# A change to a kernel

A Trainium2 kernel in Tile. Each change is traced through the code before it is run; then its result is given, and at the end why.

## The inputs

From the reference program:

~~~python
D_MODEL = 1024
BATCH = 1
SEQ = 1024
DEPTH = 1
N_MIXERS = 4
MIX_WIDTH = 256
HEAD_DIM = 64
N_HEADS = 4
NORM_EPS = 1e-6
NEG_INF = -1e30
GDN_CONV = 4
GDN_CHUNK = 64
SG_CHUNK = 128
SG_GROUPS = 4
SG_GROUP_DIM = MIX_WIDTH // SG_GROUPS
RWKV_DECAY_RANK = 64
RWKV_A_RANK = 64
RWKV_GN_EPS = 64e-5
RW_WIDTH = 3 * MIX_WIDTH + RWKV_DECAY_RANK + RWKV_A_RANK
NSA_KV_DIM = HEAD_DIM
NSA_CMP_LEN = 32
NSA_CMP_STRIDE = 16
NSA_CMP_RATIO = NSA_CMP_LEN // NSA_CMP_STRIDE
NSA_CMP_HIDDEN = 64
NSA_SEL_BLOCK = 64
NSA_N_SEL = 8
NSA_FORCE_BONUS = 1e4
NSA_WINDOW = 256
NSA_Q_BLOCK = 128
NSA_SEL_Q_BLOCK = 64
IN_SPLITS = (
    3 * MIX_WIDTH,
    N_HEADS,
    N_HEADS,
    MIX_WIDTH,
    MIX_WIDTH,
    MIX_WIDTH,
    MIX_WIDTH,
    RW_WIDTH,
    MIX_WIDTH,
    MIX_WIDTH,
    6 * NSA_KV_DIM,
    3 * N_HEADS,
    MIX_WIDTH,
    N_MIXERS * D_MODEL,
)
IN_OFFSETS = tuple(sum(IN_SPLITS[: i + 1]) for i in range(len(IN_SPLITS) - 1))
D_IN = sum(IN_SPLITS)
~~~

The reference program's inputs, by name, type and shape:

~~~text
x: float32 [1, 1024, 1024]
norm_gain: float32 [1, 1024]
w_in: float32 [1, 1024, 7956]
gdn_conv: float32 [1, 4, 768]
gdn_a_log: float32 [1, 4]
gdn_dt_bias: float32 [1, 4]
gdn_norm: float32 [1, 64]
sg_ln_gain: float32 [1, 256]
sg_ln_bias: float32 [1, 256]
sg_w_s: float32 [1, 4, 128, 128]
sg_b_s: float32 [1, 4, 128]
rw_mu: float32 [1, 896]
rw_w_up: float32 [1, 64, 256]
rw_w0: float32 [1, 256]
rw_a_up: float32 [1, 64, 256]
rw_a0: float32 [1, 256]
rw_k_k: float32 [1, 256]
rw_k_a: float32 [1, 256]
rw_r_k: float32 [1, 4, 64]
rw_gn_gain: float32 [1, 256]
rw_gn_bias: float32 [1, 256]
nsa_cmp_pos: float32 [1, 2, 32, 64]
nsa_cmp_w1: float32 [1, 2, 2048, 64]
nsa_cmp_w2: float32 [1, 2, 64, 64]
w_branch: float32 [1, 4, 256, 1024]
w_out: float32 [1, 1024, 1024]
final_gain: float32 [1024]
~~~

## The kernel

This version passes the check below. Parts that the changes do not touch are left out, as marked.

~~~python
import math
from contextlib import ExitStack
import numpy as np
import concourse.bacc as bacc
import concourse.bass as bass
import concourse.tile as tile
from concourse import mybir
from concourse.bass_utils import run_bass_kernel_spmd
F32 = mybir.dt.float32
F32R = mybir.dt.float32r
AF = mybir.ActivationFunctionType
OP = mybir.AluOpType
AX = mybir.AxisListType
PSUM = bass.MemoryType.PSUM
DRAM = bass.MemoryType.DRAM
T = 1024
D = 1024
KT = 8
KAPPA = math.exp(-0.5)
class Ctx:
    pass
def col_minus_row(G, t):
    G.nc.gpsimd.iota(t, pattern=[[1, 128]], base=0, channel_multiplier=-1, allow_small_or_imprecise_dtypes=True)
def setup(tc, ctx):
    G = Ctx()
    G.tc, G.nc, G.ctx = tc, tc.nc, ctx
    nc = tc.nc
    G.const = ctx.enter_context(tc.tile_pool(name="const", bufs=1))
    G.ps = ctx.enter_context(tc.tile_pool(name="ps", bufs=1, space=PSUM))
    G.dram = ctx.enter_context(tc.tile_pool(name="dr", bufs=1, space=DRAM))
    c = G.const
    G.ident = c.tile([128, 128], F32, name="ident")
    col_minus_row(G, G.ident)
    nc.vector.tensor_scalar(G.ident, G.ident, 0.0, None, op0=OP.is_equal)
    rel32 = c.tile([128, 32], F32, name="rel32")
    for h in range(4):
        nc.gpsimd.iota(rel32[32 * h:32 * h + 32], pattern=[[1, 32]], base=0, channel_multiplier=-1,
                       allow_small_or_imprecise_dtypes=True)
    G.maskS = c.tile([128, 32], F32, name="maskS")
    nc.vector.tensor_scalar(G.maskS, rel32, 0.0, None, op0=OP.is_gt)
    G.maskI = c.tile([128, 32], F32, name="maskI")
    nc.vector.tensor_scalar(G.maskI, rel32, 0.0, None, op0=OP.is_ge)
    inv0 = c.tile([128, 8, 32], F32, name="inv0")
# ... lines 44 to 47 left out
    G.inv0 = inv0
    G.mhalf = c.tile([128, 8], F32, name="mhalf")
    nc.vector.memset(G.mhalf, -0.5)
    G.phalf = c.tile([128, 8], F32, name="phalf")
    nc.vector.memset(G.phalf, 0.5)
    G.blk = c.tile([128, 128], F32, name="blk")
# ... lines 54 to 56 left out
    G.hsel = c.tile([128, 2, 2, 8], F32, name="hsel")
# ... lines 58 to 63 left out
def bank(G, name="m", bufs=2):
    return G.ps.tile([128, 512], F32, name=name, bufs=bufs)
def sbank(G):
    return bank(G, "sc", 3)
def pl(ap):
    return ap.rearrange("p (h i) -> p h i", h=2)
def unit_lower_inverse(G, pool, src, dst):
    nc = G.nc
    L = pool.tile([128, 32, 32], F32, name="invL")
    for c in range(4):
        nc.sync.dma_start(L[32 * c:32 * c + 32], src)
    nc.gpsimd.memset(L.rearrange("p c i -> p (c i)")[:, 0::33], 1.0)
    X = pool.tile([128, 8, 32], F32, name="invX")
    nc.scalar.copy(X, G.inv0)
    pr = pool.tile([128, 8, 32], F32, name="invP")
    for i in range(1, 32):
        j = i + 1
        nc.vector.tensor_mul(pr[:, :, :j], X[:, :, :j], L[:, None, :j, i].to_broadcast([128, 8, j]))
        nc.vector.tensor_reduce(X[:, :, i], pr[:, :, :j], axis=AX.X, op=OP.add)
    for c in range(4):
        nc.sync.dma_start(dst[:, 8 * c:8 * c + 8], X[32 * c:32 * c + 32])
def to_channels(G, pool, yo, name):
    nc = G.nc
    pt = sbank(G)
    ptv = pt.rearrange("q (m t) -> q m t", m=4)
    for m in range(4):
        nc.tensor.transpose(ptv[:, m], yo[:, 2 * m:2 * m + 2, :].rearrange("q n e -> q (n e)"), G.ident)
    yc = pool.tile([128, 2, 256], F32, name=name)
    src = pt.rearrange("q (m p h i) -> q h p m i", m=4, p=2, h=2)
    for n2 in range(2):
        for h in range(2):
            dst = yc[64 * h:64 * h + 64].rearrange("q p (m n i) -> q n p m i", m=4, n=2)[:, n2]
            nc.scalar.copy(dst, src[64 * n2:64 * n2 + 64, h])
    return yc
def rwkv(G, src, zs, y, up, cols):
    tc, nc = G.tc, G.nc
    with tc.tile_pool(name="rw", bufs=1) as P:
        prm = P.tile([128, 21], F32, name="rwp")
        nc.sync.dma_start(prm, cols)
        upt = P.tile([128, 256], F32, name="upt")
        nc.sync.dma_start(upt, up)
        mu, kk_, rk_ = prm[:, 0:7], prm[:, 11:13], prm[:, 15:17]
        omu = P.tile([128, 7], F32, name="omu")
        nc.vector.tensor_scalar(omu, mu, -1.0, 1.0, op0=OP.mult, op1=OP.add)
        hw = P.tile([128, 4], F32, name="hw")
        nc.vector.tensor_scalar(hw, prm[:, 7:11], 0.5, None, op0=OP.mult)
        ka = P.tile([128, 2, 2], F32, name="ka")
        nc.vector.tensor_scalar(ka[:, 0], prm[:, 13:15], 0.5, None, op0=OP.mult)
        nc.vector.tensor_scalar(ka[:, 1], prm[:, 13:15], -0.5, 1.0, op0=OP.mult, op1=OP.add)
        smask = P.tile([128, 256], F32, name="smask")
        nc.vector.memset(smask, 1.0)
        nc.vector.memset(smask[:, 0::32], 0.0)
        mk = P.tile([128, 4, 32], F32, name="mk")
        for b in range(4):
            nc.vector.tensor_copy(mk[:, b], G.maskS if b < 2 else G.maskI)
        mkv = mk.rearrange("q a i -> q (a i)")
        AR = [P.tile([128, 8, 2, 2, 64], F32, name=f"AR{i}") for i in range(2)]
        BK = [P.tile([128, 8, 2, 2, 64], F32, name=f"BK{i}") for i in range(2)]
        VB = [P.tile([128, 8, 2, 64], F32, name=f"Vb{i}") for i in range(1)]
        XT = [P.tile([128, 8, 64], F32, name=f"XT{i}") for i in range(2)]
        SA = [P.tile([128, 128], F32, name=f"SA{i}") for i in range(2)]
        for t in AR[:1] + BK[:1] + VB + XT[:1] + SA + AR[1:] + BK[1:] + XT[1:]:
            nc.gpsimd.memset(t, 0.0)
        S = P.tile([128, 2, 64], F32, name="S", bufs=2)
        nc.vector.memset(S, 0.0)
        vtok = G.dram.tile([T, 256], F32, name="rw_vtok")
        lsc = G.dram.tile([128, 32, 32], F32, name="rw_lsc")
        xsc = G.dram.tile([128, 32, 32], F32, name="rw_xsc")
        for q in range(4):
            t0 = 256 * q
            raw = P.tile([128, 7, 257], F32, name="raw")
# ... lines 135 to 141 left out
            xs = P.tile([128, 7, 256], F32, name="xs")
# ... lines 143 to 147 left out
            tw = P.tile([64, 256], F32, name="tw")
            nc.scalar.activation(tw, xs[0:64, 6], AF.Tanh)
            pw = bank(G)
            pa = bank(G)
            for p in range(2):
                nc.tensor.matmul(pw[:, 256 * p:256 * p + 256], upt[0:64, 128 * p:128 * p + 128], tw,
                                 start=True, stop=True)
                nc.tensor.matmul(pa[:, 256 * p:256 * p + 256], upt[64:128, 128 * p:128 * p + 128],
                                 xs[64:128, 6], start=True, stop=True)
            sg = P.tile([128, 2, 256], F32, name="sg")
            ta = P.tile([128, 2, 256], F32, name="ta")
            for p in range(2):
                nc.scalar.activation(sg[:, p], pw[:, 256 * p:256 * p + 256], AF.Tanh, scale=0.5,
                                     bias=hw[:, p:p + 1])
                nc.scalar.activation(ta[:, p], pa[:, 256 * p:256 * p + 256], AF.Tanh, scale=0.5,
                                     bias=hw[:, 2 + p:3 + p])
            nc.vector.tensor_scalar(sg, sg, 1.0, 0.5, op0=OP.add, op1=OP.mult)
            E2 = P.tile([128, 2, 256], F32, name="E2")
            for p in range(2):
                nc.vector.tensor_tensor_scan(E2[:, p], smask, sg[:, p], 0.0, op0=OP.mult, op1=OP.add)
            E0 = P.tile([128, 2, 256], F32, name="E0")
            E1 = P.tile([128, 2, 256], F32, name="E1")
            nc.vector.tensor_sub(E0, E2, sg)
            nc.scalar.activation(E0, E0, AF.Exp, scale=-KAPPA)
            nc.scalar.activation(E1, E2, AF.Exp, scale=-KAPPA)
            nc.scalar.activation(E2, E2, AF.Exp, scale=KAPPA)
            gdec = P.tile([128, 2, 8], F32, name="gdec", bufs=2)
            nc.vector.tensor_copy(gdec, E1[:, :, 31::32])
            kr = P.tile([128, 2, 256], F32, name="kr")
            k2 = P.tile([128, 2, 256], F32, name="k2")
            r2 = P.tile([128, 2, 256], F32, name="r2")
            for p in range(2):
                nc.vector.tensor_scalar(kr[:, p], k[:, p], kk_[:, p:p + 1], None, op0=OP.mult)
                nc.vector.tensor_scalar(k2[:, p], ta[:, p], ka[:, 0, p:p + 1], ka[:, 1, p:p + 1],
                                        op0=OP.mult, op1=OP.add)
            nc.vector.tensor_mul(k2, k2, k)
            for p in range(2):
                nc.vector.scalar_tensor_tensor(r2[:, p], r[:, p], rk_[:, p:p + 1], k2[:, p],
                                               op0=OP.mult, op1=OP.mult)
            sq = P.tile([128, 2, 256], F32, name="sqab")
# ... lines 188 to 192 left out
            for p in range(2):
                nc.tensor.matmul(pb[:, 256 * p:256 * p + 256], G.blk, r2[:, p], start=True, stop=True)
            nk = P.tile([128, 2, 256], F32, name="sqab")
            nc.vector.tensor_scalar(nk, pn.rearrange("q (p t) -> q p t", p=2), 1e-6, -2.0, op0=OP.add, op1=OP.mult)
            nc.vector.reciprocal(nk, nk)
            bv = P.tile([128, 2, 256], F32, name="bv", bufs=2)
            nc.vector.tensor_mul(bv, pb.rearrange("q (p t) -> q p t", p=2), v)
            for p in range(2):
                nc.scalar.activation(bv[:, p], bv[:, p], AF.Identity, bias=prm[:, 19 + p:20 + p])
            ab = ta
            nc.vector.scalar_tensor_tensor(ab, ta, 1.0, kr, op0=OP.add, op1=OP.mult)
            nc.vector.tensor_mul(ab, ab, nk)
            ar, bk = AR[q % 2], BK[q % 2]
            for h in range(2):
                hs = slice(64 * h, 64 * h + 64)
                def bd(ap):
                    return ap[hs].rearrange("q n p c -> q p n c")[:, :, :, 32 * h:32 * h + 32]
                def cv(t):
                    return t[hs].rearrange("q p (n i) -> q p n i", i=32)
                nc.vector.tensor_mul(bd(bk[:, :, 0]), cv(ab), cv(E2))
                nc.vector.tensor_mul(bd(ar[:, :, :, 0]), cv(kr), cv(E0))
                nc.vector.tensor_mul(bd(bk[:, :, 1]), cv(k2), cv(E2))
                nc.vector.tensor_mul(bd(ar[:, :, :, 1]), cv(r), cv(E1))
            vb = VB[0]
            for b in range(2):
                pv = bank(G)
                for p in range(2):
                    nc.tensor.transpose(pv[:, 128 * p:128 * p + 128], v[:, p, 128 * b:128 * b + 128], G.ident)
                vt = P.tile([128, 256], F32, name="vt")
                nc.scalar.copy(vt, pv[:, :256])
                nc.sync.dma_start(vtok[t0 + 128 * b:t0 + 128 * b + 128], vt)
            for h in range(4):
                nc.sync.dma_start(vb[32 * h:32 * h + 32, :, h // 2, :],
                                  vtok[t0:t0 + 256, 64 * h:64 * h + 64].rearrange("(n i) e -> i n e", i=32))
            LB = P.tile([128, 8, 128], F32, name="LB", bufs=2)
            MK = P.tile([128, 8, 128], F32, name="MK", bufs=2)
            for g in range(2):
                n4 = slice(4 * g, 4 * g + 4)
                for w in range(2):
                    pp = bank(G)
                    ppv = pp.rearrange("q (n c) -> q n c", n=4)
                    for n in range(4):
                        for p in range(2):
                            nc.tensor.matmul(ppv[64 * p:64 * p + 64, n], bk[:, 4 * g + n, w, p],
                                             ar[:, 4 * g + n, p].rearrange("q a c -> q (a c)"),
                                             start=True, stop=True)
                    nc.vector.tensor_mul((LB, MK)[w][:, n4], ppv, mkv[:, None, :].to_broadcast([128, 4, 128]))
            for h in range(4):
                nc.sync.dma_start(
                    lsc[32 * q:32 * q + 32].rearrange("(n h) j i -> h j n i", h=4)[h],
                    LB[32 * h:32 * h + 32, :, 32 * (h % 2):32 * (h % 2) + 32])
            unit_lower_inverse(G, P, lsc[32 * q:32 * q + 32], xsc[32 * q:32 * q + 32])
            xt = XT[q % 2]
            for h in range(4):
                nc.sync.dma_start(xt[32 * h:32 * h + 32, :, 32 * (h % 2):32 * (h % 2) + 32],
                                  xsc[32 * q:32 * q + 32].rearrange("(n h) c i -> h c n i", h=4)[h])
            O = P.tile([128, 8, 64], F32, name="O")
            for n in range(8):
                S2 = P.tile([128, 2, 64], F32, name="S", bufs=2)
                Sg = P.tile([128, 2, 64], F32, name="Sg", bufs=2)
                nc.vector.tensor_mul(Sg, S, gdec[:, :, n:n + 1].to_broadcast([128, 2, 64]))
                pt = sbank(G)
                for w in range(2):
                    nc.tensor.transpose(pt[:, 128 * w:128 * w + 128],
                                        bk[:, n, w].rearrange("q p c -> q (p c)"), G.ident)
                TBK = P.tile([128, 2, 128], F32, name="TBK", bufs=2)
                nc.scalar.copy(TBK, pt[:, 0:256].rearrange("q (w c) -> q w c", w=2))
                py = sbank(G)
                for p in range(2):
                    rs_ = slice(64 * p, 64 * p + 64)
                    nc.tensor.matmul(py[rs_, :64], MK[rs_, n, 0:64], vb[rs_, n, p], start=True, stop=False)
                    nc.tensor.matmul(py[rs_, :64], ar[:, n, p, 0], S[:, p], start=False, stop=True)
                R = P.tile([128, 64], F32, name="R", bufs=2)
                nc.vector.tensor_copy(R, py[:, :64])
                px = sbank(G)
                sa = SA[n % 2]
                for p in range(2):
                    rs_ = slice(64 * p, 64 * p + 64)
                    nc.tensor.matmul(px[rs_, :64], xt[rs_, n], R[rs_], start=True, stop=True)
                nc.vector.tensor_copy(sa[0:64, 0:64], px[0:64, :64])
                nc.scalar.copy(sa[64:128, 64:128], px[64:128, :64])
                ps = sbank(G)
                nc.tensor.matmul(ps[:, :128], TBK[:, 1], vb[:, n].rearrange("q p e -> q (p e)"),
                                 start=True, stop=False)
                nc.tensor.matmul(ps[:, :128], TBK[:, 0], sa, start=False, stop=True)
                for p in range(2):
                    nc.vector.scalar_tensor_tensor(S2[:, p], ps[:, 64 * p:64 * p + 64], gdec[:, p, n:n + 1],
                                                   Sg[:, p], op0=OP.mult, op1=OP.add)
                po = sbank(G)
                for p in range(2):
                    rs_ = slice(64 * p, 64 * p + 64)
                    nc.tensor.matmul(po[rs_, :64], MK[rs_, n, 64:128], vb[rs_, n, p], start=True, stop=False)
                    nc.tensor.matmul(po[rs_, :64], ar[:, n, p, 1], S[:, p], start=False, stop=False)
                    nc.tensor.matmul(po[rs_, :64], LB[rs_, n, 64:128], sa[rs_, 64 * p:64 * p + 64],
                                     start=False, stop=True)
                nc.scalar.copy(O[:, n], po[:, :64])
                S = S2
            st = P.tile([128, 3, 8], F32, name="st")
            nc.vector.tensor_reduce(st[:, 0], O, axis=AX.X, op=OP.add)
            nc.vector.tensor_scalar(st[:, 0], st[:, 0], 1.0 / 64, None, op0=OP.mult)
            nc.vector.tensor_sub(O, O, st[:, 0, :, None].to_broadcast([128, 8, 64]))
            sqo = P.tile([128, 8, 64], F32, name="sqo")
            nc.scalar.activation(sqo, O, AF.Square)
            nc.vector.tensor_reduce(st[:, 1], sqo, axis=AX.X, op=OP.add)
            nc.vector.tensor_scalar(st[:, 1], st[:, 1], 1.0 / 64, 64e-5, op0=OP.mult, op1=OP.add)
            nc.gpsimd.tensor_tensor(st[:, 1], st[:, 1], G.mhalf[:, 0:8], op=OP.pow)
            nc.vector.tensor_mul(O, O, st[:, 1, :, None].to_broadcast([128, 8, 64]))
            yc = to_channels(G, P, O, "sqo")
            zt = P.tile([128, 2, 256], F32, name="zt")
# ... lines 302 to 307 left out
def gdn(G, src, small, zs, y, conv, hp, gnw):
    tc, nc = G.tc, G.nc
    with tc.tile_pool(name="gd", bufs=1) as P:
        cw = P.tile([128, 6, 4], F32, name="cw")
        nc.sync.dma_start(cw, conv)
        hpt = P.tile([128, 2], F32, name="hpt")
        nc.sync.dma_start(hpt, hp)
        gw = P.tile([128, 1], F32, name="gw")
        nc.sync.dma_start(gw, gnw)
        nc.vector.tensor_scalar(gw, gw, 0.5, None, op0=OP.mult)
        KQ = [P.tile([128, 8, 2, 2, 64], F32, name=f"KQ{i}") for i in range(2)]
        XT = [P.tile([128, 8, 64], F32, name=f"gXT{i}") for i in range(2)]
        SA = [P.tile([128, 128], F32, name=f"gSA{i}") for i in range(2)]
        trib = P.tile([128, 4, 32], F32, name="trib")
        onb = P.tile([128, 4, 32], F32, name="onb")
        hb = P.tile([128, 2, 2, 64], F32, name="hb")
        for t in KQ + XT + SA + [trib, onb, hb]:
            nc.gpsimd.memset(t, 0.0)
        for h in range(4):
            hs = slice(32 * h, 32 * h + 32)
            nc.vector.tensor_copy(trib[hs, h], G.maskI[hs])
            nc.vector.memset(onb[hs, h], 1.0)
            nc.vector.memset(hb[hs, h // 2, h % 2], 1.0)
        ab = P.tile([128, 2, 32], F32, name="abp")
        for w in range(2):
            for h in range(4):
                nc.sync.dma_start(ab[32 * h:32 * h + 32, w],
                                  small[4 * w + h].rearrange("(n i) -> i n", i=32))
        w_ = [P.tile([128, 32], F32, name=f"w{i}") for i in range(6)]
        xa, ax, e, z, z2, acc = w_
        nc.vector.tensor_scalar(xa, ab[:, 0], hpt[:, 1:2], None, op0=OP.add)
        nc.vector.scalar_tensor_tensor(ax, xa, -1.0, xa, op0=OP.mult, op1=OP.max)
        nc.scalar.activation(e, ax, AF.Exp, scale=-1.0)
# ... lines 341 to 350 left out
        ea = P.tile([128, 1], F32, name="ea")
        nc.scalar.activation(ea, hpt[:, 0:1], AF.Exp)
        nc.vector.tensor_scalar(acc, acc, ea, -1.0, op0=OP.mult, op1=OP.mult)
        beta = P.tile([128, 32], F32, name="beta")
        nc.scalar.activation(beta, ab[:, 1], AF.Tanh, scale=0.5)
        nc.vector.tensor_scalar(beta, beta, 1.0, 0.5, op0=OP.add, op1=OP.mult)
        pg = bank(G)
# ... lines 358 to 362 left out
        gc = P.tile([128, 32], F32, name="gc")
        nc.vector.tensor_copy(gc, pg[:, 0:32])
        ko = P.tile([128, 32], F32, name="ko")
        nc.vector.tensor_sub(ko, pg[:, 32:64], gc)
        nc.scalar.activation(ko, ko, AF.Exp)
        egc = P.tile([128, 2, 32], F32, name="egc")
        nc.scalar.activation(egc[:, 0], gc, AF.Exp)
        nc.vector.tensor_scalar(egc[:, 1], egc[:, 0], -1.0, None, op0=OP.mult)
        gl = P.tile([128, 2, 32], F32, name="gl")
        nc.scalar.activation(gl, pg[:, 64:128].rearrange("q (p n) -> q p n", p=2), AF.Exp)
        gcr = G.dram.tile([4, T], F32, name="gd_gc")
        DI = P.tile([128, 32, 32], F32, name="DI")
        for h in range(4):
            nc.sync.dma_start(gcr[h].rearrange("(n i) -> i n", i=32), gc[32 * h:32 * h + 32])
            nc.sync.dma_start(DI[32 * h:32 * h + 32].rearrange("q n i -> q (n i)"),
                              gcr[h:h + 1].to_broadcast([32, T]))
        nc.vector.tensor_sub(DI, DI, gc[:, :, None].to_broadcast([128, 32, 32]))
        ng = P.tile([128, 32], F32, name="ng")
        nc.vector.tensor_scalar(ng, G.maskI, 1.0, 1e30, op0=OP.subtract, op1=OP.mult)
        nc.vector.tensor_mul(DI, DI, G.maskI[:, None, :].to_broadcast([128, 32, 32]))
        nc.vector.tensor_add(DI, DI, ng[:, None, :].to_broadcast([128, 32, 32]))
        nc.scalar.activation(DI, DI, AF.Exp)
        DS = P.tile([128, 32, 32], F32, name="DS")
        nc.vector.tensor_mul(DS, DI, G.maskS[:, None, :].to_broadcast([128, 32, 32]))
        S = P.tile([128, 2, 64], F32, name="gS", bufs=2)
        nc.vector.memset(S, 0.0)
        vtok = G.dram.tile([T, 256], F32, name="gd_vtok")
        lsc = G.dram.tile([128, 32, 32], F32, name="gd_lsc")
        xsc = G.dram.tile([128, 32, 32], F32, name="gd_xsc")
        for q in range(4):
            t0 = 256 * q
            c0 = 8 * q
            raw = P.tile([128, 6, 259], F32, name="graw")
# ... lines 396 to 402 left out
            cv_ = P.tile([128, 6, 256], F32, name="cvt")
# ... lines 404 to 408 left out
            th = P.tile([128, 6, 256], F32, name="gth")
            nc.scalar.activation(th, cv_, AF.Tanh, scale=0.5)
            kq = KQ[q % 2]
            for w in range(2):
                s0 = 2 * (1 - w)
                for h in range(2):
                    hs = slice(64 * h, 64 * h + 64)
                    kqw = kq[hs, :, w].rearrange("q n p c -> q p n c")[:, :, :, 32 * h:32 * h + 32]
                    def cvw(t):
                        return t[hs, s0:s0 + 2].rearrange("q p (n i) -> q p n i", i=32)
# ... lines 419 to 427 left out
            rs = P.tile([8, 256], F32, name="grs")
            nc.scalar.copy(rs, pr[0:8, 0:256])
            rp = P.tile([128, 2, 8], F32, name="grp", bufs=2)
            pw = bank(G)
            for n in range(8):
                for h in range(4):
                    nc.tensor.matmul(pw[32 * h:32 * h + 32, 2 * n:2 * n + 2], rs[:, 32 * n:32 * n + 32],
                                     G.ident[0:8, h:h + 5:4], start=True, stop=True)
            nc.vector.tensor_scalar(rp, pw[:, 0:16].rearrange("q (n w) -> q w n", w=2), 4e-6, None, op0=OP.add)
            cn = P.tile([128, 2, 8], F32, name="gcn", bufs=2)
# ... lines 438 to 440 left out
            hf = P.tile([128, 8], F32, name="ghf")
            nc.gpsimd.tensor_tensor(hf, rp[:, 1], G.phalf, op=OP.pow)
            DL = P.tile([128, 8, 32], F32, name="DL")
            nc.vector.tensor_mul(DL, DS[:, c0:c0 + 8], cn[:, 1, :, None].to_broadcast([128, 8, 32]))
            for b in range(2):
                pv = bank(G)
                for p in range(2):
                    nc.tensor.transpose(pv[:, 128 * p:128 * p + 128],
                                        cv_[:, 4 + p, 128 * b:128 * b + 128], G.ident)
                vt = P.tile([128, 256], F32, name="gvt", bufs=2)
                nc.scalar.copy(vt, pv[:, :256])
                nc.sync.dma_start(vtok[t0 + 128 * b:t0 + 128 * b + 128], vt)
            V = P.tile([128, 8, 64], F32, name="gV", bufs=2)
            for h in range(4):
                nc.sync.dma_start(V[32 * h:32 * h + 32],
                                  vtok[t0:t0 + 256, 64 * h:64 * h + 64].rearrange("(n i) e -> i n e", i=32))
            nc.vector.tensor_mul(V, V, hf[:, :, None].to_broadcast([128, 8, 64]))
            KK = P.tile([128, 8, 2, 64], F32, name="gKK", bufs=2)
            TB = P.tile([128, 8, 128], F32, name="gTB", bufs=2)
            for g in range(2):
                n4 = slice(4 * g, 4 * g + 4)
                pp = bank(G)
                ppv = pp.rearrange("q (n w c) -> q n w c", n=4, w=2)
                for n in range(4):
                    for p in range(2):
                        nc.tensor.matmul(ppv[64 * p:64 * p + 64, n], kq[:, 4 * g + n, 0, p],
                                         kq[:, 4 * g + n, :, p], start=True, stop=True)
                for w, d in ((0, DL[:, n4]), (1, DI[:, c0 + 4 * g:c0 + 4 * g + 4])):
                    nc.vector.tensor_mul(KK[:, n4, w].rearrange("q n (h i) -> q n h i", h=2),
                                         ppv[:, :, w].rearrange("q n (h i) -> q n h i", h=2),
                                         d[:, :, None, :].to_broadcast([128, 4, 2, 32]))
                pt = bank(G)
                for n in range(4):
                    nc.tensor.transpose(pt[:, 128 * n:128 * n + 128],
                                        kq[:, 4 * g + n, 0].rearrange("q p c -> q (p c)"), G.ident)
                for n in range(4):
                    nn = c0 + 4 * g + n
                    nc.scalar.activation(TB[:, 4 * g + n], pt[:, 128 * n:128 * n + 128], AF.Copy,
                                         scale=ko[:, nn:nn + 1])
            for h in range(4):
                nc.sync.dma_start(
                    lsc[32 * q:32 * q + 32].rearrange("(n h) j i -> h j n i", h=4)[h],
                    KK[32 * h:32 * h + 32, :, 0, 32 * (h % 2):32 * (h % 2) + 32])
            unit_lower_inverse(G, P, lsc[32 * q:32 * q + 32], xsc[32 * q:32 * q + 32])
            xt = XT[q % 2]
            for h in range(4):
                nc.sync.dma_start(xt[32 * h:32 * h + 32, :, 32 * (h % 2):32 * (h % 2) + 32],
                                  xsc[32 * q:32 * q + 32].rearrange("(n h) c i -> h c n i", h=4)[h])
            O = P.tile([128, 8, 64], F32, name="gO")
            for n in range(8):
                nn = 8 * q + n
                S2 = P.tile([128, 2, 64], F32, name="gS", bufs=2)
                py = sbank(G)
                for p in range(2):
                    nc.tensor.matmul(py[64 * p:64 * p + 64, :64], kq[:, n, 0, p], S[:, p], start=True, stop=True)
                R = P.tile([128, 64], F32, name="gR", bufs=2)
                nc.vector.scalar_tensor_tensor(R, py[:, :64], egc[:, 1, nn:nn + 1], V[:, n],
                                               op0=OP.mult, op1=OP.add)
                px = sbank(G)
                sa = SA[n % 2]
                for p in range(2):
                    rs_ = slice(64 * p, 64 * p + 64)
                    nc.tensor.matmul(px[rs_, :64], xt[rs_, n], R[rs_], start=True, stop=True)
                nc.vector.tensor_scalar(sa[0:64, 0:64], px[0:64, :64], cn[0:64, 0, n:n + 1], None, op0=OP.mult)
                nc.scalar.activation(sa[64:128, 64:128], px[64:128, :64], AF.Copy, scale=cn[64:128, 0, n:n + 1])
                ps = sbank(G)
                nc.tensor.matmul(ps[:, :128], TB[:, n], sa, start=True, stop=True)
# ... lines 508 to 513 left out
                O1 = P.tile([128, 64], F32, name="gO1", bufs=2)
# ... lines 515 to 521 left out
                S = S2
            sqo = P.tile([128, 8, 64], F32, name="gsqo")
            nc.scalar.activation(sqo, O, AF.Square)
            st = P.tile([128, 3, 8], F32, name="gst")
# ... lines 526 to 531 left out
            zt = P.tile([128, 2, 256], F32, name="ztg")
# ... lines 533 to 535 left out
def gelu2(nc, x, t, engine_mul):
    nc.scalar.activation(t, x, AF.Square)
    nc.vector.tensor_scalar(t, t, 0.044715, 1.0, op0=OP.mult, op1=OP.add)
    engine_mul(t, t, x)
    nc.scalar.activation(t, t, AF.Tanh, scale=math.sqrt(2.0 / math.pi))
    nc.vector.scalar_tensor_tensor(x, t, 1.0, x, op0=OP.add, op1=OP.mult)
def gmlp(G, src, zs, y, ws, bs, lg, lb):
    tc, nc = G.tc, G.nc
    with tc.tile_pool(name="gm", bufs=1) as P:
        w = P.tile([128, 4, 128], F32, name="gmw")
        nc.sync.dma_start(w, ws)
        b = P.tile([128, 2, 128], F32, name="gmb")
        nc.sync.dma_start(b, bs)
        lt = P.tile([128, 2], F32, name="gmg")
        nc.sync.dma_start(lt, lg)
        l = P.tile([128, 4, 64], F32, name="gml")
        nc.sync.dma_start(l, lb)
        tril = P.tile([128, 128], F32, name="tril")
# ... lines 554 to 561 left out
        for half in range(2):
            t0 = 512 * half
            x = P.tile([128, 4, 512], F32, name="gmx")
            for a in (2, 3, 0, 1):
                nc.sync.dma_start(x[:, a], src[a][:, t0:t0 + 512])
            t = P.tile([128, 4, 512], F32, name="gmt")
            z = P.tile([128, 2, 512], F32, name="gmz")
# ... lines 569 to 573 left out
            vt = P.tile([128, 4, 4, 64], F32, name="gmv")
            for n2 in range(2):
# ... lines 576 to 582 left out
                st = P.tile([128, 3, 8], F32, name="gms")
# ... lines 584 to 586 left out
                sq = P.tile([128, 8, 64], F32, name="gmq")
# ... lines 588 to 592 left out
            yt = P.tile([128, 2, 512], F32, name="gmy")
# ... lines 594 to 605 left out
NPARK = 24
NEG = -float(2 ** 100)
def nsa(G, q, kv, small, zs, y, pos, w1, w2):
    tc, nc = G.tc, G.nc
    from_h = [2.0 ** (-8.0 * (h + 1) / 4) for h in range(4)]
    with tc.tile_pool(name="ns", bufs=1) as P0:
        P = P0
        KA = {}
        KB = {}
        VS = {}
        for s in (1, 2):
            KA[s] = P.tile([128, T], F32R, name=f"KA{s}")
            KB[s] = P.tile([128, T], F32R, name=f"KB{s}")
            VS[s] = P.tile([128, 8, 128], F32R, name=f"VS{s}")
        KA[0] = P.tile([128, 64], F32R, name="KA0")
        KB[0] = P.tile([128, 64], F32R, name="KB0")
        VC = P.tile([128, 2, 128], F32R, name="VC")
        QA = [P.tile([128, 4, 128], F32R, name=f"QA{i}") for i in range(2)]
        QB = [P.tile([128, 4, 128], F32R, name=f"QB{i}") for i in range(2)]
        i0, i1 = G.ident[64:96, 64:65], G.ident[64:96, 65:66]
        sl = P.tile([128, 4, 2], F32, name="nsl")
# ... lines 627 to 629 left out
        post = P.tile([128, T], F32, name="npos")
        nc.gpsimd.iota(post[64:96], pattern=[[1, T]], base=0, channel_multiplier=0,
                       allow_small_or_imprecise_dtypes=True)
        cm = P.tile([128, 8, 64], F32, name="ncm")
        nc.gpsimd.iota(cm, pattern=[[128, 8], [-16, 64]], base=-31, channel_multiplier=1,
                       allow_small_or_imprecise_dtypes=True)
        cv0 = P.tile([128, 64], F32, name="ncv")
# ... lines 637 to 639 left out
        fm = P.tile([128, 8, 16], F32, name="nfm")
        fn_ = P.tile([128, 8, 16], F32, name="nfn")
# ... lines 642 to 648 left out
        dg = P.tile([128, 128], F32, name="ndg")
        col_minus_row(G, dg)
        fw = P.tile([128, 128], F32, name="nfw")
        nc.vector.tensor_scalar(fw, dg, 0.0, NEG, op0=OP.is_le, op1=OP.mult)
        nc.vector.tensor_scalar(dg, dg, 0.0, NEG, op0=OP.is_gt, op1=OP.mult)
        with tc.tile_pool(name="nt", bufs=1) as TP:
            kvt = TP.tile([128, 3, T], F32, name="kvt")
            for a in range(3):
                nc.sync.dma_start(kvt[:, a], kv[a])
            w1t = TP.tile([128, 32, 64], F32, name="w1t")
            nc.sync.dma_start(w1t, w1)
            w2t = TP.tile([128, 64], F32, name="w2t")
            nc.sync.dma_start(w2t, w2)
            pt_ = TP.tile([128, 32], F32, name="pt_")
            nc.sync.dma_start(pt_, pos)
            xp = TP.tile([128, 32, 64], F32, name="xp")
# ... lines 665 to 674 left out
            hid = TP.tile([128, 64], F32, name="hid")
            ht = TP.tile([128, 64], F32, name="ht")
# ... lines 677 to 683 left out
            kc = TP.tile([64, 64], F32, name="kc")
            nc.vector.tensor_copy(kc, pk[0:64, 0:64])
            vc = TP.tile([64, 64], F32, name="vc")
            nc.vector.tensor_copy(vc, pv[0:64, 0:64])
            vz = TP.tile([128, 128], F32, name="vz")
# ... lines 689 to 699 left out
            n64 = TP.tile([128, 64], F32, name="n64")
# ... lines 701 to 705 left out
            eb = TP.tile([128, T], F32, name="eb")
            nc.gpsimd.iota(eb[96:128], pattern=[[1, T]], base=0, channel_multiplier=-64,
                           allow_small_or_imprecise_dtypes=True)
            e2 = TP.tile([128, T], F32, name="e2")
# ... lines 710 to 719 left out
            gr = TP.tile([12, T], F32, name="gr")
# ... lines 721 to 724 left out
            gt = P.tile([128, 8, 4, 3], F32, name="ngt")
            nc.scalar.activation(gt.rearrange("q a b c -> q (a b c)"), pg[:, 0:96], AF.Tanh, scale=0.5)
            nc.vector.tensor_scalar(gt, gt, 1.0, 0.5, op0=OP.add, op1=OP.mult)
        with tc.tile_pool(name="nm", bufs=1) as P:
            def scores(po, h, K, s, c0, n, qa, qb):
                nc.tensor.matmul(po, qa[0:K, h], KA[s][0:K, c0:c0 + n], start=True, stop=False)
                nc.tensor.matmul(po, qb[:, h], KB[s][:, c0:c0 + n], start=False, stop=True)
            def stage_a(i):
                qs = slice(128 * i, 128 * i + 128)
                qa, qb = QA[i % 2], QB[i % 2]
                q4 = P.tile([64, 4, 128], F32, name="q4", bufs=2)
# ... lines 736 to 748 left out
                ec = P.tile([128, 4, 64], F32, name="ec", bufs=2)
                nc.vector.tensor_add(ec, pcv, cm[:, i, None, :].to_broadcast([128, 4, 64]))
                mx = P.tile([128, 4, 4], F32, name="mx", bufs=2)
# ... lines 752 to 761 left out
                s1 = P.tile([128, 64], F32, name="s1", bufs=2)
                nc.vector.tensor_reduce(s1, ec.rearrange("q h n -> q n h"), axis=AX.X, op=OP.add)
                im = P.tile([128, 2, 16], F32, name="im", bufs=2)
# ... lines 765 to 770 left out
                m8 = P.tile([128, 8], F32, name="m8", bufs=2)
# ... lines 772 to 782 left out
                ch = P.tile([128, 2, 256], F32R, name="ch", bufs=2)
# ... lines 784 to 786 left out
            def stage_b(i, qs, qa, qb, ch):
                pieces = []
                for s, k0 in ((2, max(0, i - 2)), (1, 0)):
                    nk = 128 * (i + 1 - k0)
                    groups = [(c, min(512, nk - c)) for c in range(0, nk, 512)]
                    Pt = [P.tile([128, 4, 512], F32, name="P", bufs=3) for _ in groups]
                    ss = P.tile([128, 3, 4], F32, name="ss", bufs=2)
                    m2 = P.tile([128, 4, 2], F32, name="m2", bufs=2)
# ... lines 795 to 821 left out
            def stage_c(i, qs, ch, pieces):
                po = bank(G, "acc", 1)
                for idx, (s, kt, Pt, kk) in enumerate(pieces):
# ... lines 825 to 827 left out
                    hi = P.tile([128, 512], F32R, name="phi", bufs=2)
                    lo = P.tile([128, 512], F32R, name="plo", bufs=2)
# ... lines 830 to 840 left out
                ot = P.tile([64, 512], F32, name="ot", bufs=2)
                nc.scalar.copy(ot, po[64:128])
                yt = P.tile([128, 2, 128], F32, name="yt", bufs=2)
# ... lines 844 to 847 left out
                zt = P.tile([128, 2, 128], F32, name="ztn", bufs=2)
# ... lines 849 to 853 left out
            A = stage_a(0)
            for i in range(8):
                pieces = stage_b(i, *A)
                cur = A
                if i < 7:
                    A = stage_a(i + 1)
                stage_c(i, cur[0], cur[3], pieces)
def body(tc, xT, x, w, wsm, rw_up, rw_cols, gd_conv, gd_hp, gd_gw, gm_ws, gm_bs, gm_lg, gm_lb,
         ns_pos, ns_w1, ns_w2, wb, wo, gains, fgain, out):
    nc = tc.nc
    with ExitStack() as ctx:
        G = setup(tc, ctx)
        hpool = ctx.enter_context(tc.tile_pool(name="h", bufs=1))
        sp = ctx.enter_context(tc.tile_pool(name="stream", bufs=1))
        gn = G.const.tile([128, 8], F32, name="gains")
        nc.sync.dma_start(gn, gains)
        one = G.const.tile([128, 1], F32, name="one")
        nc.vector.memset(one, 1.0)
        hh = hpool.tile([128, 8, T], F32R, name="hh")
        hl = hpool.tile([128, 8, T], F32R, name="hl")
        def load_w(src, k0, n):
            wt = sp.tile([128, 4, 128], F32, name="wt", bufs=3)
            nc.sync.dma_start(wt[:, :, :n], src[:, k0:k0 + 4])
            return wt
        def split_w(wt):
            wh = sp.tile([128, 4, 128], F32R, name="wh", bufs=3)
            nc.scalar.copy(wh, wt)
            wl = sp.tile([128, 4, 128], F32R, name="wl", bufs=3)
            nc.gpsimd.tensor_sub(wl, wt, wh.bitcast(F32))
            return wh, wl
        def col_tile(c, evac):
            parts = [split_w(load_w(w[c], 4 * kh, 128)) for kh in range(2)]
            for th in range(2):
                sl = slice(512 * th, 512 * th + 512)
                p = bank(G, "st", 2)
                for k in range(8):
                    wh, wl = parts[k // 4]
                    kk = k % 4
                    nc.tensor.matmul(p, wh[:, kk], hh[:, k, sl], start=(k == 0), stop=False)
                    nc.tensor.matmul(p, wl[:, kk], hh[:, k, sl], start=False, stop=False)
                    nc.tensor.matmul(p, wh[:, kk], hl[:, k, sl], start=False, stop=(k == 7))
                evac(p, sl)
        def stage():
            return sp.tile([128, 512], F32, name="stg", bufs=4)
        def park(dst):
            def f(p, sl):
                s = stage()
                nc.scalar.copy(s, p)
                nc.sync.dma_start(dst[:, sl], s)
            return f
        def park_silu(dst):
            def f(p, sl):
                t = stage()
                nc.scalar.activation(t, p, AF.Tanh, scale=0.5)
                s = stage()
                nc.scalar.copy(s, p)
                nc.vector.scalar_tensor_tensor(s, t, 1.0, s, op0=OP.add, op1=OP.mult)
                nc.sync.dma_start(dst[:, sl], s)
            return f
        def park_gate(dst):
            def f(p, sl):
                t = stage()
                nc.scalar.activation(t, p, AF.Tanh, scale=0.5)
                nc.sync.dma_start(dst[:, sl], t)
            return f
        def dtiles(name, n):
            return [G.dram.tile([128, T], F32, name=f"{name}{i}") for i in range(n)]
        with tc.tile_pool(name="xp", bufs=1) as XP:
            for half in range(2):
                sl = slice(512 * half, 512 * half + 512)
                xt = XP.tile([128, 8, 512], F32, name="xt", bufs=2)
                acc = XP.tile([128, 512], F32, name="xacc", bufs=2)
                for k in range(8):
                    nc.sync.dma_start(xt[:, k], xT[k][:, sl])
                    sq = acc if k == 0 else XP.tile([128, 512], F32, name="xsq", bufs=2)
# ... lines 929 to 934 left out
                rs = XP.tile([128, 4], F32, name="xrs", bufs=2)
# ... lines 936 to 946 left out
        Y = [G.dram.tile([2, 128, T], F32, name=f"y{i}_") for i in range(4)]
        Z = [G.dram.tile([2, 128, T], F32, name=f"z{i}_") for i in range(4)]
        rwd = G.dram.tile([7, 128, T], F32, name="rwd")
        gdd = G.dram.tile([6, 128, T], F32, name="gdd")
# ... lines 951 to 954 left out
        smd = G.dram.tile([20, T], F32, name="smd")
# ... lines 956 to 960 left out
        with tc.tile_pool(name="sm", bufs=1) as SM:
            ws = SM.tile([128, 8, 2, 32], F32R, name="ws")
            wz = SM.tile([128, 8, 2, 32], F32, name="wz")
# ... lines 964 to 1001 left out
        with tc.tile_pool(name="wo0", bufs=1) as W0:
            def out_weights(pool, half):
                a = pool.tile([128, 8, 512], F32R, name=f"woh{half}")
                b = pool.tile([128, 8, 512], F32R, name=f"wol{half}")
                for k in range(8):
                    t = pool.tile([128, 512], F32, name="wot", bufs=2)
                    nc.sync.dma_start(t, wo[k][:, 512 * half:512 * half + 512])
                    nc.scalar.copy(a[:, k], t)
                    nc.gpsimd.tensor_sub(b[:, k], t, a[:, k].bitcast(F32))
                return a, b
            with tc.tile_pool(name="mg", bufs=1) as M:
                mixed = M.tile([128, 8, T], F32, name="mixed")
                for n, i in enumerate(order):
                    yh = M.tile([128, 2, T], F32R, name="yh")
                    yl = M.tile([128, 2, T], F32R, name="yl")
                    for k in range(2):
                        yr = M.tile([128, T], F32, name="yr", bufs=2)
# ... lines 1019 to 1021 left out
                    if n == 3:
                        mh = hpool.tile([128, 8, T], F32R, name="hh")
                        ml = hpool.tile([128, 8, T], F32R, name="hl")
                        wo_half0 = out_weights(W0, 0)
                    for j in range(8):
                        gt = M.tile([128, T], F32, name="gt", bufs=2)
# ... lines 1028 to 1031 left out
                        wbt = M.tile([128, 2, 128], F32, name="wbt", bufs=2)
                        nc.sync.dma_start(wbt, wb[i, j])
                        wbh = M.tile([128, 2, 128], F32R, name="wbh", bufs=2)
                        wbl = M.tile([128, 2, 128], F32R, name="wbl", bufs=2)
# ... lines 1036 to 1055 left out
            with tc.tile_pool(name="fin", bufs=1) as FP:
                fg = FP.tile([128, T], F32, name="fg")
                nc.sync.dma_start(fg, fgain)
                wo_half1 = out_weights(FP, 1)
                o0 = FP.tile([128, 8, 512], F32, name="o0")
                ss = FP.tile([128, 8, 2], F32, name="ss")
                for half, (a, b) in enumerate((wo_half0, wo_half1)):
                    sl = slice(512 * half, 512 * half + 512)
                    for t in range(8):
                        ts = slice(128 * t, 128 * t + 128)
                        xr = FP.tile([128, 512], F32, name="xr", bufs=2)
# ... lines 1067 to 1072 left out
                        o = FP.tile([128, 512], F32, name="o1", bufs=2) if half else o0[:, t]
                        nc.vector.tensor_add(o, p, xr)
                        jk = FP.tile([128, 512], F32, name="jk", bufs=2)
                        nc.scalar.activation(jk, o, AF.Square, accum_out=ss[:, t, half:half + 1])
                        if half:
                            r = FP.tile([128, 1], F32, name="r", bufs=2)
# ... lines 1079 to 1085 left out
W = 256
_OFF = np.cumsum([0, 3 * W, 4, 4, W, W, W, W, 896, W, W, 384, 12, W, 4 * D])
(O_QKV, O_A, O_B, O_GZ, O_U, O_V, O_SZ, O_RW, O_RZ, O_Q, O_KV, O_G, O_NZ, O_M, _END) = [int(v) for v in _OFF]
_COLS = []
def _take(off, n):
    first = len(_COLS)
    _COLS.extend(range(off + 128 * i, off + 128 * i + 128) for i in range(n))
    return first
C_RW, C_RWZ, C_GD, C_GDZ = _take(O_RW, 7), _take(O_RZ, 2), _take(O_QKV, 6), _take(O_GZ, 2)
C_NK, C_NQ, C_NZ = _take(O_KV, 3), _take(O_Q, 2), _take(O_NZ, 2)
C_GM, C_GMZ, C_MG = _take(O_U, 4), _take(O_SZ, 2), _take(O_M, 32)
_PERM = np.concatenate([np.arange(r.start, r.stop) for r in _COLS])
_SMALL = np.concatenate([np.arange(O_A, O_A + 8), np.arange(O_G, O_G + 12)])
def _layout(x, norm_gain, w_in, gdn_conv, gdn_a_log, gdn_dt_bias, gdn_norm, sg_ln_gain, sg_ln_bias,
            sg_w_s, sg_b_s, rw_mu, rw_w_up, rw_w0, rw_a_up, rw_a0, rw_k_k, rw_k_a, rw_r_k, rw_gn_gain,
            rw_gn_bias, nsa_cmp_pos, nsa_cmp_w1, nsa_cmp_w2, w_branch, w_out, final_gain):
    def col(a):
        return a.reshape(-1, 128).T
    wi = w_in[0]
    xx = x[0]
    return dict(
# ... lines 1107 to 1115 left out
        gd_gw=np.tile(gdn_norm[0], 2)[:, None],
# ... lines 1117 to 1119 left out
        gm_lb=np.tile(sg_ln_bias[0].reshape(4, 64)[None], (128, 1, 1)),
# ... lines 1121 to 1126 left out
        fgain=np.tile(final_gain, (128, 1)),
    )
def kernel(**inputs):
# ... lines 1130 to 1133 left out
    for n, a in arrays.items():
        name = f"in_{n}_dram"
        ins[name] = np.ascontiguousarray(a)
        args.append(nc.dram_tensor(name, a.shape, mybir.dt.from_np(a.dtype), kind="ExternalInput").ap())
    o = nc.dram_tensor("out_0_dram", (8, 128, D), F32, kind="ExternalOutput").ap()
# ... lines 1139 to 1143 left out
~~~

## The check

Each version is built for the chip and then run in the instruction-level simulator with its race detector on. The run must end, and the outputs must be finite and agree with the reference within bounds. A version can fail by a data race, a semaphore race, a deadlock, NaN or inf, wrong values, a read of memory that it has not written, or a refusal by the build. The simulator fills memory that was never written with NaN and refuses most reads of bytes that still belong to an earlier tile. Tile gives a tile its slot at its first write; tiles of one tag take their slots in the order in which the code first writes them, while other ready work may be reordered; a deadlock over slots is found when the kernel is built.

## Change 1, to the kernel above

~~~diff
--- before.py
+++ after.py
@@ -119,10 +119,8 @@
         mkv = mk.rearrange("q a i -> q (a i)")
         AR = [P.tile([128, 8, 2, 2, 64], F32, name=f"AR{i}") for i in range(2)]
         BK = [P.tile([128, 8, 2, 2, 64], F32, name=f"BK{i}") for i in range(2)]
-        VB = [P.tile([128, 8, 2, 64], F32, name=f"Vb{i}") for i in range(1)]
         XT = [P.tile([128, 8, 64], F32, name=f"XT{i}") for i in range(2)]
-        SA = [P.tile([128, 128], F32, name=f"SA{i}") for i in range(2)]
-        for t in AR[:1] + BK[:1] + VB + XT[:1] + SA + AR[1:] + BK[1:] + XT[1:]:
+        for t in AR[:1] + BK[:1] + XT[:1] + AR[1:] + BK[1:] + XT[1:]:
             nc.gpsimd.memset(t, 0.0)
         S = P.tile([128, 2, 64], F32, name="S", bufs=2)
         nc.vector.memset(S, 0.0)
@@ -145,7 +143,7 @@
                 nc.vector.scalar_tensor_tensor(xs[:, s], raw[:, s, 0:256], mu[:, s:s + 1], xs[:, s],
                                                op0=OP.mult, op1=OP.add)
             r, k, v = xs[:, 0:2], xs[:, 2:4], xs[:, 4:6]
-            tw = P.tile([64, 256], F32, name="tw")
+            tw = P.tile([64, 256], F32, name="vt")
             nc.scalar.activation(tw, xs[0:64, 6], AF.Tanh)
             pw = bank(G)
             pa = bank(G)
@@ -175,7 +173,7 @@
             nc.vector.tensor_copy(gdec, E1[:, :, 31::32])
             kr = P.tile([128, 2, 256], F32, name="kr")
             k2 = P.tile([128, 2, 256], F32, name="k2")
-            r2 = P.tile([128, 2, 256], F32, name="r2")
+            r2 = P.tile([128, 2, 256], F32, name="sg")
             for p in range(2):
                 nc.vector.tensor_scalar(kr[:, p], k[:, p], kk_[:, p:p + 1], None, op0=OP.mult)
                 nc.vector.tensor_scalar(k2[:, p], ta[:, p], ka[:, 0, p:p + 1], ka[:, 1, p:p + 1],
@@ -209,11 +207,11 @@
                     return ap[hs].rearrange("q n p c -> q p n c")[:, :, :, 32 * h:32 * h + 32]
                 def cv(t):
                     return t[hs].rearrange("q p (n i) -> q p n i", i=32)
-                nc.vector.tensor_mul(bd(bk[:, :, 0]), cv(ab), cv(E2))
+                nc.vector.tensor_mul(bd(bk[:, :, :, 0]), cv(ab), cv(E2))
                 nc.vector.tensor_mul(bd(ar[:, :, :, 0]), cv(kr), cv(E0))
-                nc.vector.tensor_mul(bd(bk[:, :, 1]), cv(k2), cv(E2))
+                nc.vector.tensor_mul(bd(bk[:, :, :, 1]), cv(k2), cv(E2))
                 nc.vector.tensor_mul(bd(ar[:, :, :, 1]), cv(r), cv(E1))
-            vb = VB[0]
+            sv = P.tile([128, 8, 2, 64], F32, name="sv", bufs=2)
             for b in range(2):
                 pv = bank(G)
                 for p in range(2):
@@ -222,25 +220,21 @@
                 nc.scalar.copy(vt, pv[:, :256])
                 nc.sync.dma_start(vtok[t0 + 128 * b:t0 + 128 * b + 128], vt)
             for h in range(4):
-                nc.sync.dma_start(vb[32 * h:32 * h + 32, :, h // 2, :],
+                nc.sync.dma_start(sv[64 + 32 * (h % 2):96 + 32 * (h % 2), :, h // 2],
                                   vtok[t0:t0 + 256, 64 * h:64 * h + 64].rearrange("(n i) e -> i n e", i=32))
-            LB = P.tile([128, 8, 128], F32, name="LB", bufs=2)
-            MK = P.tile([128, 8, 128], F32, name="MK", bufs=2)
-            for g in range(2):
-                n4 = slice(4 * g, 4 * g + 4)
-                for w in range(2):
-                    pp = bank(G)
-                    ppv = pp.rearrange("q (n c) -> q n c", n=4)
-                    for n in range(4):
-                        for p in range(2):
-                            nc.tensor.matmul(ppv[64 * p:64 * p + 64, n], bk[:, 4 * g + n, w, p],
-                                             ar[:, 4 * g + n, p].rearrange("q a c -> q (a c)"),
-                                             start=True, stop=True)
-                    nc.vector.tensor_mul((LB, MK)[w][:, n4], ppv, mkv[:, None, :].to_broadcast([128, 4, 128]))
-            for h in range(4):
+            BA = P.tile([128, 16, 128], F32, name="BA", bufs=2)
+            for g in range(4):
+                pp = bank(G)
+                ppv = pp.rearrange("q (m c) -> q m c", m=4)
+                for m in range(4):
+                    n, p = 2 * g + m // 2, m % 2
+                    nc.tensor.matmul(ppv[:, m], bk[:, n, p].rearrange("q w c -> q (w c)"),
+                                     ar[:, n, p].rearrange("q a c -> q (a c)"), start=True, stop=True)
+                nc.vector.tensor_mul(BA[:, 4 * g:4 * g + 4], ppv, mkv[:, None, :].to_broadcast([128, 4, 128]))
+            for h in range(2):
                 nc.sync.dma_start(
-                    lsc[32 * q:32 * q + 32].rearrange("(n h) j i -> h j n i", h=4)[h],
-                    LB[32 * h:32 * h + 32, :, 32 * (h % 2):32 * (h % 2) + 32])
+                    lsc[32 * q:32 * q + 32].rearrange("(m h) j i -> h j m i", h=2)[h],
+                    BA[32 * h:32 * h + 32, :, 32 * h:32 * h + 32])
             unit_lower_inverse(G, P, lsc[32 * q:32 * q + 32], xsc[32 * q:32 * q + 32])
             xt = XT[q % 2]
             for h in range(4):
@@ -252,39 +246,34 @@
                 Sg = P.tile([128, 2, 64], F32, name="Sg", bufs=2)
                 nc.vector.tensor_mul(Sg, S, gdec[:, :, n:n + 1].to_broadcast([128, 2, 64]))
                 pt = sbank(G)
-                for w in range(2):
-                    nc.tensor.transpose(pt[:, 128 * w:128 * w + 128],
-                                        bk[:, n, w].rearrange("q p c -> q (p c)"), G.ident)
+                for p in range(2):
+                    nc.tensor.transpose(pt[:, 128 * p:128 * p + 128],
+                                        bk[:, n, p].rearrange("q w c -> q (w c)"), G.ident)
                 TBK = P.tile([128, 2, 128], F32, name="TBK", bufs=2)
-                nc.scalar.copy(TBK, pt[:, 0:256].rearrange("q (w c) -> q w c", w=2))
+                nc.scalar.copy(TBK, pt[:, 0:256].rearrange("q (p c) -> q p c", p=2))
                 py = sbank(G)
                 for p in range(2):
                     rs_ = slice(64 * p, 64 * p + 64)
-                    nc.tensor.matmul(py[rs_, :64], MK[rs_, n, 0:64], vb[rs_, n, p], start=True, stop=False)
+                    nc.tensor.matmul(py[rs_, :64], BA[64:128, 2 * n + p, 0:64], sv[64:128, n, p], start=True, stop=False)
                     nc.tensor.matmul(py[rs_, :64], ar[:, n, p, 0], S[:, p], start=False, stop=True)
                 R = P.tile([128, 64], F32, name="R", bufs=2)
                 nc.vector.tensor_copy(R, py[:, :64])
                 px = sbank(G)
-                sa = SA[n % 2]
                 for p in range(2):
                     rs_ = slice(64 * p, 64 * p + 64)
-                    nc.tensor.matmul(px[rs_, :64], xt[rs_, n], R[rs_], start=True, stop=True)
-                nc.vector.tensor_copy(sa[0:64, 0:64], px[0:64, :64])
-                nc.scalar.copy(sa[64:128, 64:128], px[64:128, :64])
+                    nc.tensor.matmul(px[0:64, 64 * p:64 * p + 64], xt[rs_, n], R[rs_], start=True, stop=True)
+                nc.vector.tensor_copy(sv[0:64, n], px[0:64, 0:128].rearrange("q (p e) -> q p e", p=2))
                 ps = sbank(G)
-                nc.tensor.matmul(ps[:, :128], TBK[:, 1], vb[:, n].rearrange("q p e -> q (p e)"),
-                                 start=True, stop=False)
-                nc.tensor.matmul(ps[:, :128], TBK[:, 0], sa, start=False, stop=True)
+                for p in range(2):
+                    nc.tensor.matmul(ps[:, 64 * p:64 * p + 64], TBK[:, p], sv[:, n, p], start=True, stop=True)
                 for p in range(2):
                     nc.vector.scalar_tensor_tensor(S2[:, p], ps[:, 64 * p:64 * p + 64], gdec[:, p, n:n + 1],
                                                    Sg[:, p], op0=OP.mult, op1=OP.add)
                 po = sbank(G)
                 for p in range(2):
                     rs_ = slice(64 * p, 64 * p + 64)
-                    nc.tensor.matmul(po[rs_, :64], MK[rs_, n, 64:128], vb[rs_, n, p], start=True, stop=False)
-                    nc.tensor.matmul(po[rs_, :64], ar[:, n, p, 1], S[:, p], start=False, stop=False)
-                    nc.tensor.matmul(po[rs_, :64], LB[rs_, n, 64:128], sa[rs_, 64 * p:64 * p + 64],
-                                     start=False, stop=True)
+                    nc.tensor.matmul(po[rs_, :64], ar[:, n, p, 1], S[:, p], start=True, stop=False)
+                    nc.tensor.matmul(po[rs_, :64], BA[:, 2 * n + p, 64:128], sv[:, n, p], start=False, stop=True)
                 nc.scalar.copy(O[:, n], po[:, :64])
                 S = S2
             st = P.tile([128, 3, 8], F32, name="st")
~~~

### Trace

1. The hunks, in order.
- `VB`, `SA` and their memsets are removed.
- `tw` [64,256] moves to tag "vt", shared with `vt` [128,256], one slot.
- `r2` moves to tag "sg", shared with `sg`, one slot.
- `bk` is written as [q,n,p,w,c] instead of [q,n,w,p,c].
- New `sv` [128,8,2,64], bufs=2, no memset; the V DMAs go to partitions 64..127.
- `LB`, `MK` become `BA` [128,16,128]; four "m" banks of four 128x128 matmuls; `lsc` filled by 2 DMAs.
- Chunk loop: transposes per p; `py` reads `BA[64:128]`, `sv[64:128]`; `px` outputs move to `px[0:64, 64p:64p+64]`; one copy into `sv[0:64, n]`; `ps` has two single matmuls; `po` has two matmuls per p.

2. Tag "vt". Can the single slot deadlock? The order of first writes per q is `tw`, `vt` (b=0), `vt` (b=1), then `tw` of q+1. `tw` is read only by the two `pw` matmuls, which need `upt`, `tw` and an "m" bank. `vt` is released by the DMA to `vtok`, which needs nothing from q+1. The slot is sized to the larger tile. The chain runs forward only.

3. Tag "sg". `r2` is first written by `scalar_tensor_tensor(r2[:, p], r[:, p], rk_, k2[:, p])`. The last printed readers of `sg` are the scan and `tensor_sub(E0, E2, sg)`, both earlier in the code and independent of `r2`. `r2` is read by the `pb` matmuls. `sg` of q+1 needs `r2` released while holding `pw`, `pa` of q+1; those banks are first written after `pb` of q in tag order, so `pb` is not starved. Lines 188 to 192 are left out. The printed lines give no cycle.

4. Layout of `bk`. `bk[:, :, :, 0]` is [q,n,p,c], which `bd` rearranges to [q,p,n,c] and cuts to columns 32h..32h+31, the form already used for `ar`. The other half of the columns keeps the zeros from the memset, which stays for `BK` and `AR`. Both w are converted, and both readers use `bk[:, n, p]` with "(w c)", contiguous 128 columns.

5. Writers of `sv`. For h=0..3 the DMA writes partitions 64..95 (h=0,2) or 96..127 (h=1,3), index p=h//2, all 8 n. The four together cover `sv[64:128]` wholly. `sv[0:64, n]` is written by `tensor_copy(sv[0:64, n], px[0:64, 0:128]...)`. At n=0, `py` reads only `sv[64:128, 0, p]`; `ps` and `po` read `sv[:, 0, p]` after the copy of the same trip. The same holds at n=4 and n=7. No unwritten byte is read, so the missing memset is harmless.

6. `BA` and `lsc`. At g=0, m=0..3 gives (n,p)=(0,0),(0,1),(1,0),(1,1); at g=3, m=3 gives (7,1). Index 4g+m equals 2n+p. Each output is 128 columns over 128 partitions, four fill 512 columns, each with start and stop. Rows are (w,h',i), columns (a,h',i). The mask depends on column block only: strict for a=0, inclusive for a=1, and `maskS`, `maskI` repeat per 32 partitions, so rows 0..63 equal old `LB` for pair p and rows 64..127 old `MK`. The `lsc` row is 2m+h' = 4n+2p+h', the old "(n h)" order that the `xt` reload expects. The source is w=0, a=0, diagonal block. Values agree.

7. `ps` and `po`. `TBK[:, p]` has rows (w,c) and columns q; `sv[:, n, p]` has rows SA then V, matching w=0 then w=1. The output [128,64] for p is B·SA + K·V, as before; each has start=True and nothing accumulates. `po[rs_]`: start on `ar·S` (K=128), then `BA[:, 2n+p, 64:128]` against `sv[:, n, p]` (K=128) adds the old LB and MK terms. p=0 uses quadrants 0,1 and p=1 quadrants 2,3, so the groups do not clear each other's bits. Both are full-row matmuls.

8. `py`. The first matmul now contracts over partitions 64..127 for both p; `lhsT` and `rhs` both start at 64. For p=0 it writes partitions 0..63, followed by the K=128 matmul into the same region. The K=128 matmul covers rows 64..127 as well, so the two are not on disjoint rows of the array. The two K=64 matmuls are both on row tile 64 and write different quadrants. A row-64, column-0 position also occurs in `pa`; the Trainium skill, "TensorE: Matmul & The Clock Gate", allows positions at 0/32/64/96 that match the operands' start partitions, which this does. No conflict is found here.

9. `px`. The line is `nc.tensor.matmul(px[0:64, 64 * p:64 * p + 64], xt[rs_, n], R[rs_], start=True, stop=True)`. At q=0, n=0: p=0 reads partitions 0..63 (row tile 0) and writes partitions 0..63, columns 0..63. p=1 reads partitions 64..127 (row tile 64) and writes partitions 0..63, columns 64..127 of the same tile, hence the same bank and the same quadrants 0 and 1. Before the change p=1 wrote partitions 64..127, quadrants 2 and 3. Is anything ordering the pair? Both become ready together, on `R` and `xt`; they are neighbours on TensorE and touch different bytes, so no data dependency lies between them, and the code adds no wait. The Trainium skill, "PSUM — Partial Sum Buffer", states that different row tiles cannot access one bank at the same time, that software must synchronise them, and that two TensorE writes from different row tiles of one tiling mode into one bank and quadrant raise the collision error at four or more fp32 columns; here each writes 64. Matmuls start and complete in program order, but those on distinct row groups run overlapped, so queue order does not separate them. The values alone would be right: the second start clears bits only, and the first result is complete. The conflict is present in all 32 trips and first met at q=0, n=0.

10. Removed block. The pair `tensor_copy`/`scalar.copy` out of `px` becomes one VectorE copy, fp32 from PSUM to SBUF, both starting at partition 0, which is legal. Its dependence on both `px` matmuls is tracked by Tile and comes after the pair, so it does not order them with each other. The per-`SA` reuse waits vanish with `SA`; `sv[0:64, n]` is a fresh region per n.

11. Space. `BA` takes 8 KiB x 2, equal to `LB` plus `MK`. `sv` takes 8 KiB against 4 KiB + 1 KiB for `VB` and `SA`; `tw` and `r2` free 1 KiB and 2 KiB. The net change is zero. PSUM tags are unchanged. The "sc" ring of 3 sees `pt`, `py`, `px`, `ps`, `po` as before, each released before the third following tile.

12. Weighing. Tags, layout, coverage, space and arithmetic close. The one fault is step 9, certain on every schedule, since the two matmuls come from row tiles 0 and 64 into one bank and quadrant with nothing between them. The build is expected to complete, and the race detector is expected to report a PSUM bank conflict at the first `px` pair in `rwkv`.

Verdict before the run: it fails with a data race (chance of passing: 17 in 100).

### Result

The version failed with a data race.

~~~text
PsumBankConflict: PSUM bank conflict (core 0): PE WRITE(sc_1232) and the earlier PE WRITE(sc_1232) both use PSUM bank 5, partitions 0-31, and nothing orders them: the earlier instruction is PE instruction #854 and engine PE is only synchronized with PE instructions through #830. PSUM collision: two Tensor Engine matmuls from different row tiles (stationary operands at SBUF partitions 0 and 64, tiling mode 64x64) write the same PSUM bank quadrant (partitions 0-63 and 0-63) without ordering. The PE array runs different row tiles of one tiling mode concurrently; on trn2 this is NRT error 1004 (PSUM_COLLISION) at 4 or more fp32 columns per matmul and silently wrong sums at 1-2 columns.
Prior Instruction I-1233 :  PE Matmult wait:S[DMAHW6_49]>=240 out=[dt.float32@sc_1232_set:[[512, 64], [1, 64]]] in=[dt.float32@R_1230_set:[[64, 64], [1, 64]], dt.float32@XT0_1001_set:[[512, 64], [1, 64]]] start_tensor_calc=True stop_tensor_calc=True tile_size=(64, 64) tile_position=(0, 0) 
Current Instruction I-1234 :  PE Matmult wait:S[DMAHW0_49]>=256 out=[dt.float32@sc_1232_set+64:[[512, 64], [1, 64]]] in=[dt.float32@R_1230_set+4096:[[64, 64], [1, 64]], dt.float32@XT0_1001_set+32768:[[512, 64], [1, 64]]] start_tensor_calc=True stop_tensor_calc=True tile_size=(64, 64) tile_position=(64, 0)  update:S[PE_49]++1
~~~

## Trying a fix

Step 9 found this. `sc_1232` is `px`; the message's instructions I-1233 and I-1234 are its p=0 and p=1 matmuls, at tile positions (0, 0) and (64, 0), meeting in bank 5. The repair must give the second output other quadrants; PSUM needs no further bank.

~~~diff
--- before.py
+++ after.py
@@ -262,6 +262,7 @@
                 for p in range(2):
                     rs_ = slice(64 * p, 64 * p + 64)
-                    nc.tensor.matmul(px[0:64, 64 * p:64 * p + 64], xt[rs_, n], R[rs_], start=True, stop=True)
-                nc.vector.tensor_copy(sv[0:64, n], px[0:64, 0:128].rearrange("q (p e) -> q p e", p=2))
+                    nc.tensor.matmul(px[rs_, :64], xt[rs_, n], R[rs_], start=True, stop=True)
+                nc.vector.tensor_copy(sv[0:64, n, 0], px[0:64, :64])
+                nc.scalar.copy(sv[0:64, n, 1], px[64:128, :64])
                 ps = sbank(G)
                 for p in range(2):
~~~

The pair again writes quadrants 0,1 and 2,3, as `px` did before the change. The new point is the ScalarE copy from partitions 64..127 to 0..63; `nc.scalar.copy(ot, po[64:128])` already makes such a move. Both copies precede `ps` and fill `sv[0:64, n]`; space is unchanged. In `py`, a K=64 matmul on row tile 64 before a K=128 one was already present for p=1. A hidden slot cycle through left-out lines remains the main risk. Chance of passing: 88 in 100.

The patched version passed the check.

The pass confirms that `px[rs_, :64]` clears the message and that the values agree; the patched version was not run on a chip. The patch cures the fault and gives up only the single VectorE copy out of `px`. A second `sbank(G)` tile for p=1 is another possible place, untried; "must give the second output other quadrants" was therefore too strict, since another bank would also keep the two writes apart. The forecast's "hidden slot cycle" guessed at left-out lines; that risk was already closed, since the failing version had been built and the patch adds no tile, only a copy out of `px` into `sv`, which already has its slot by then.

## Why change 1 failed

The deciding rule is in the message and in the Trainium skill, "PSUM — Partial Sum Buffer": unordered writes from different row tiles of one tiling mode into one bank and quadrant collide, with error 1004 from four fp32 columns. Each write here has 64, so a chip would be harmed too. Before the change `px[rs_, :64]` kept p=1 in quadrants 2 and 3. The vendor sentence there forbids the whole bank, which is wider; the patch still shares one.

The trace in hindsight. Step 9 decided it and holds on the collision. One phrase there is false: "Both become ready together, on `R` and `xt`". The halves of `xt` come from different DMAs (h=0,1 and h=2,3), and the two matmuls wait on different DMA semaphores; neither wait orders the pair. Step 11 recounts correctly: 8 − 5 − 3 = 0 KiB. Step 3 rested on left-out lines, as did "read only" in step 2; the build completed with both shared tags, so no slot deadlock exists. The layout and values of steps 5 to 7 were compared only when the patched version passed. No second fault showed.

To carry over. When a change moves the outputs of matmuls with K of 64 or less whose operands start at different partitions, list row tile, bank and quadrants for each pair that nothing orders. Different row tiles of one tiling mode writing the same bank and quadrant with nothing ordering them collide even in disjoint columns.
